# Adaptive-modulation columns: PE transposes with a vector-engine reduction in place of selector matmuls

A Trainium2 kernel in raw Bass, reviewed for correctness before it was run.

## The reference

~~~python
import jax, jax.numpy as jnp
from jax import lax
import numpy as np
D_MODEL = 1024
BATCH = 1
SEQ = 128
DEPTH = 1
DEC_BATCH = 1
DEC_SEQ = 256
PAST_LEN = 128
GRID_W = 64
D_MIX = D_MODEL
D_RNN = D_MIX // 2
D_FOURIER = D_MIX - D_RNN
RNN_HEADS = 8
RNN_HEAD_DIM = D_RNN // RNN_HEADS
CONV_W = 4
CONV_LEFT = 2
RG_C = 8.0
FOURIER_GROUPS = 4
FOURIER_GROUP_DIM = D_FOURIER // FOURIER_GROUPS
D_IN = 2 * D_RNN + D_FOURIER
N_GROUPS = 4
EXPERTS_PER_GROUP = 4
N_EXPERTS = N_GROUPS * EXPERTS_PER_GROUP
TOP_K = 2
D_EXPERT = D_MODEL // 2
ALPHA = (2.0 * DEPTH) ** 0.25
BETA = (8.0 * DEPTH) ** -0.25
LN_EPS = 1e-5
N_MOD = 6
kernel_name = "hybrid_rglru_fnet_hmoe_flow_step"
def layer_norm(x, g, b):
    xf = x.astype(jnp.float32)
    mu = jnp.mean(xf, axis=-1, keepdims=True)
    var = jnp.mean(jnp.square(xf - mu), axis=-1, keepdims=True)
    y = (xf - mu) * lax.rsqrt(var + LN_EPS)
    return (y * g.astype(jnp.float32) + b.astype(jnp.float32)).astype(x.dtype)
def pos_embed_2d(n, d, dtype):
    rows = n // GRID_W
    r = jnp.repeat(jnp.arange(rows, dtype=jnp.float32), GRID_W)
    col = jnp.tile(jnp.arange(GRID_W, dtype=jnp.float32), rows)
    q = d // 4
    freqs = 1.0 / (10000.0 ** (jnp.arange(q, dtype=jnp.float32) / q))
    ar = r[:, None] * freqs[None]
    ac = col[:, None] * freqs[None]
    emb = jnp.concatenate([jnp.sin(ar), jnp.cos(ar), jnp.sin(ac), jnp.cos(ac)], axis=-1)
    return emb.astype(dtype)
def centred_conv(x, w, b):
    n = x.shape[1]
    xp = jnp.pad(x, ((0, 0), (CONV_LEFT, CONV_W - 1 - CONV_LEFT), (0, 0)))
    out = xp[:, 0:n] * w[0]
    for k in range(1, CONV_W):
        out = out + xp[:, k:k + n] * w[k]
    return out + b
def block_diag(x, w, b):
    bsz, n, _ = x.shape
    xh = x.reshape(bsz, n, RNN_HEADS, RNN_HEAD_DIM)
    y = jnp.einsum('bnhi,hij->bnhj', xh, w).reshape(bsz, n, D_RNN)
    return y + b
def _lin_combine(left, right):
    a1, b1 = left
    a2, b2 = right
    return a1 * a2, a2 * b1 + b2
def rglru_scan(x, wa, ba, wi, bi, lam, h0, reverse):
    xf = x.astype(jnp.float32)
    r = jax.nn.sigmoid(block_diag(x, wa, ba).astype(jnp.float32))
    i = jax.nn.sigmoid(block_diag(x, wi, bi).astype(jnp.float32))
    log_a = -RG_C * r * jax.nn.softplus(-lam.astype(jnp.float32))
    a = jnp.exp(log_a)
    mult = jnp.sqrt(-jnp.expm1(2.0 * log_a))
    bt = mult * i * xf
    h0f = h0.astype(jnp.float32)
    if reverse:
        bt = bt.at[:, -1].add(a[:, -1] * h0f)
    else:
        bt = bt.at[:, 0].add(a[:, 0] * h0f)
    _, h = lax.associative_scan(_lin_combine, (a, bt), axis=1, reverse=reverse)
    final = h[:, 0] if reverse else h[:, -1]
    return h.astype(x.dtype), final.astype(x.dtype)
def rglru_bidir(x, wa, ba, wi, bi, lam, h0):
    hf, sf = rglru_scan(x, wa[0], ba[0], wi[0], bi[0], lam[0], h0[:, 0], False)
    hb, sb = rglru_scan(x, wa[1], ba[1], wi[1], bi[1], lam[1], h0[:, 1], True)
    return hf + hb, jnp.stack([sf, sb], axis=1)
def fourier_mix(x, w, b):
    bsz, n, _ = x.shape
    xg = x.reshape(bsz, n, FOURIER_GROUPS, FOURIER_GROUP_DIM).astype(jnp.float32)
    f = jnp.fft.fft2(xg, axes=(1, 3), norm='ortho').real.astype(x.dtype)
    y = jnp.einsum('bngi,gij->bngj', f, w).reshape(bsz, n, D_FOURIER)
    return y + b
def hier_moe(h, wg, bg, we, be, w_gate, w_up, w_down):
    bsz, n, d = h.shape
    t = h.reshape(bsz * n, d)
    ntok = t.shape[0]
    pg = jax.nn.softmax((t @ wg + bg).astype(jnp.float32), axis=-1)
    g = jnp.argmax(pg, axis=-1)
    p_top = jnp.take_along_axis(pg, g[:, None], axis=-1)
    le = (t @ we + be).astype(jnp.float32).reshape(ntok, N_GROUPS, EXPERTS_PER_GROUP)
    le_g = jnp.take_along_axis(le, g[:, None, None], axis=1)[:, 0]
    pe = jax.nn.softmax(le_g, axis=-1)
    v, idx = lax.top_k(pe, TOP_K)
    v = v / jnp.sum(v, axis=-1, keepdims=True)
    w_k = p_top * v
    eidx = g[:, None] * EXPERTS_PER_GROUP + idx
    comb = jnp.sum(jax.nn.one_hot(eidx, N_EXPERTS, dtype=jnp.float32) * w_k[..., None], axis=1)
    hg = jnp.einsum('td,edf->tef', t, w_gate)
    hu = jnp.einsum('td,edf->tef', t, w_up)
    hid = jax.nn.silu(hg) * hu * comb[..., None].astype(t.dtype)
    out = jnp.einsum('tef,efd->td', hid, w_down)
    return out.reshape(bsz, n, d)
def trunk_layer(x, mod, h0, p):
    sh1, sc1, g1, sh2, sc2, g2 = [mod[:, k, None, :] for k in range(N_MOD)]
    h = x * (1.0 + sc1) + sh1
    u = h @ p['w_in']
    xr = u[..., :D_RNN]
    gr = u[..., D_RNN:2 * D_RNN]
    xf = u[..., 2 * D_RNN:]
    xr = centred_conv(xr, p['conv_w'], p['conv_b'])
    yr, states = rglru_bidir(xr, p['rg_wa'], p['rg_ba'], p['rg_wi'], p['rg_bi'], p['rg_lam'], h0)
    yr = yr * jax.nn.gelu(gr)
    yf = fourier_mix(xf, p['fn_w'], p['fn_b'])
    mix = jnp.concatenate([yr, yf], axis=-1) @ p['w_out']
    x = layer_norm(ALPHA * x + g1 * mix, p['ln1_g'], p['ln1_b'])
    h2 = x * (1.0 + sc2) + sh2
    y2 = hier_moe(h2, p['router_g_w'], p['router_g_b'], p['router_e_w'], p['router_e_b'],
                  p['ex_w_gate'], p['ex_w_up'], p['ex_w_down'])
    x = layer_norm(ALPHA * x + g2 * y2, p['ln2_g'], p['ln2_b'])
    return x, states
def setup_inputs(seed: int = 0) -> dict:
    key = jax.random.key(seed)
    ks = jax.random.split(key, 40)
    f32 = jnp.float32
    def nrm(k, shape, s):
        return jax.random.normal(k, shape, f32) * s
    lam_u = jax.random.uniform(ks[13], (DEPTH, 2, D_RNN), f32, 0.9, 0.999)
    return {
        'x_prompt': nrm(ks[0], (BATCH, SEQ, D_MODEL), 1.0),
        'x_sample': nrm(ks[1], (DEC_BATCH, DEC_SEQ, D_MODEL), 1.0),
        'state_rglru': nrm(ks[2], (DEC_BATCH, DEPTH, 2, D_RNN), 0.5),
        'c': nrm(ks[3], (DEC_BATCH, D_MODEL), 1.0),
        'c_ctx': nrm(ks[4], (D_MODEL,), 1.0),
        'ln_in_g': 1.0 + nrm(ks[5], (D_MODEL,), 0.02),
        'ln_in_b': nrm(ks[6], (D_MODEL,), 0.02),
        'w_ada': nrm(ks[7], (DEPTH, D_MODEL, N_MOD * D_MODEL), 0.5 * D_MODEL ** -0.5),
        'b_ada': nrm(ks[8], (DEPTH, N_MOD * D_MODEL), 0.02),
        'w_in': nrm(ks[9], (DEPTH, D_MODEL, D_IN), D_MODEL ** -0.5),
        'conv_w': nrm(ks[10], (DEPTH, CONV_W, D_RNN), CONV_W ** -0.5),
        'conv_b': nrm(ks[11], (DEPTH, D_RNN), 0.02),
        'rg_wa': nrm(ks[12], (DEPTH, 2, RNN_HEADS, RNN_HEAD_DIM, RNN_HEAD_DIM), RNN_HEAD_DIM ** -0.5),
        'rg_ba': nrm(ks[14], (DEPTH, 2, D_RNN), 0.02),
        'rg_wi': nrm(ks[15], (DEPTH, 2, RNN_HEADS, RNN_HEAD_DIM, RNN_HEAD_DIM), RNN_HEAD_DIM ** -0.5),
        'rg_bi': nrm(ks[16], (DEPTH, 2, D_RNN), 0.02),
        'rg_lam': jnp.log(lam_u) - jnp.log1p(-lam_u),
        'fn_w': nrm(ks[17], (DEPTH, FOURIER_GROUPS, FOURIER_GROUP_DIM, FOURIER_GROUP_DIM), FOURIER_GROUP_DIM ** -0.5),
        'fn_b': nrm(ks[18], (DEPTH, D_FOURIER), 0.02),
        'w_out': nrm(ks[19], (DEPTH, D_MIX, D_MODEL), BETA * D_MIX ** -0.5),
        'ln1_g': 1.0 + nrm(ks[20], (DEPTH, D_MODEL), 0.02),
        'ln1_b': nrm(ks[21], (DEPTH, D_MODEL), 0.02),
        'router_g_w': nrm(ks[22], (DEPTH, D_MODEL, N_GROUPS), D_MODEL ** -0.5),
        'router_g_b': nrm(ks[23], (DEPTH, N_GROUPS), 0.01),
        'router_e_w': nrm(ks[24], (DEPTH, D_MODEL, N_EXPERTS), D_MODEL ** -0.5),
        'router_e_b': nrm(ks[25], (DEPTH, N_EXPERTS), 0.01),
        'ex_w_gate': nrm(ks[26], (DEPTH, N_EXPERTS, D_MODEL, D_EXPERT), D_MODEL ** -0.5),
        'ex_w_up': nrm(ks[27], (DEPTH, N_EXPERTS, D_MODEL, D_EXPERT), D_MODEL ** -0.5),
        'ex_w_down': nrm(ks[28], (DEPTH, N_EXPERTS, D_EXPERT, D_MODEL), BETA * D_EXPERT ** -0.5),
        'ln2_g': 1.0 + nrm(ks[29], (DEPTH, D_MODEL), 0.02),
        'ln2_b': nrm(ks[30], (DEPTH, D_MODEL), 0.02),
    }
def reference(x_prompt, x_sample, state_rglru, c, c_ctx, ln_in_g, ln_in_b, w_ada, b_ada, w_in,
              conv_w, conv_b, rg_wa, rg_ba, rg_wi, rg_bi, rg_lam, fn_w, fn_b, w_out, ln1_g, ln1_b,
              router_g_w, router_g_b, router_e_w, router_e_b, ex_w_gate, ex_w_up, ex_w_down,
              ln2_g, ln2_b):
    n_lat = x_sample.shape[1]
    xp = layer_norm(x_prompt, ln_in_g, ln_in_b)
    xs = layer_norm(x_sample + pos_embed_2d(n_lat, D_MODEL, x_sample.dtype)[None], ln_in_g, ln_in_b)
    silu_c = jax.nn.silu(c)
    silu_ctx = jax.nn.silu(c_ctx)[None]
    new_states = []
    for l in range(DEPTH):
        p = {
            'w_in': w_in[l], 'conv_w': conv_w[l], 'conv_b': conv_b[l],
            'rg_wa': rg_wa[l], 'rg_ba': rg_ba[l], 'rg_wi': rg_wi[l], 'rg_bi': rg_bi[l], 'rg_lam': rg_lam[l],
            'fn_w': fn_w[l], 'fn_b': fn_b[l], 'w_out': w_out[l], 'ln1_g': ln1_g[l], 'ln1_b': ln1_b[l],
            'router_g_w': router_g_w[l], 'router_g_b': router_g_b[l],
            'router_e_w': router_e_w[l], 'router_e_b': router_e_b[l],
            'ex_w_gate': ex_w_gate[l], 'ex_w_up': ex_w_up[l], 'ex_w_down': ex_w_down[l],
            'ln2_g': ln2_g[l], 'ln2_b': ln2_b[l],
        }
        mod_ctx = (silu_ctx @ w_ada[l] + b_ada[l]).reshape(1, N_MOD, D_MODEL)
        mod_lat = (silu_c @ w_ada[l] + b_ada[l]).reshape(-1, N_MOD, D_MODEL)
        h0_ctx = jnp.zeros((xp.shape[0], 2, D_RNN), xp.dtype)
        xp, st_ctx = trunk_layer(xp, mod_ctx, h0_ctx, p)
        new_states.append(st_ctx)
        xs, _ = trunk_layer(xs, mod_lat, state_rglru[:, l], p)
    new_state_rglru = jnp.stack(new_states, axis=1)
    return (xp, xs, new_state_rglru)
_drawn_inputs = setup_inputs
def setup_inputs(seed=0):
    import zlib
    import numpy as np
    out = dict(_drawn_inputs(seed))
    spreads = {}
    factors = {'state_rglru': 6.233,
     'rg_ba': 8.0,
     'rg_bi': 6.576,
     'fn_b': 25.2,
     'ln1_g': 2.905,
     'ln1_b': 2.694,
     'router_g_b': 21.77,
     'router_e_b': 41.8,
     'ln2_g': 8.628,
     'ln2_b': 8.138}
    for name, (base, spread) in spreads.items():
        noise = np.random.default_rng([zlib.crc32(name.encode()), seed]).standard_normal(out[name].shape)
        drawn = base * np.exp(spread * noise) if base else spread * noise
        out[name] = __import__('jax').numpy.asarray(drawn.astype(out[name].dtype))
    for name, factor in factors.items():
        out[name] = (out[name] * factor).astype(out[name].dtype)
    return out
~~~

## The kernel before

This version passed the check below.

Parts that the change does not touch are left out, as marked.

~~~python
from contextlib import ExitStack
import numpy as np
import concourse.bass as bass
from concourse import mybir
F32 = mybir.dt.float32
F32R = mybir.dt.float32r
BF16 = mybir.dt.bfloat16
I32 = mybir.dt.int32
ALU = mybir.AluOpType
ACT = mybir.ActivationFunctionType
AX = mybir.AxisListType
P = 128
D = 1024
KD = D // P
SEQ = 128
LAT = 256
TOK = SEQ + LAT
NT = TOK // P
DR = D // 2
CR = DR // P
FG = 4
NE = 16
NG = 4
EPG = NE // NG
FE = D // 2
KF = FE // P
GRID_W = 64
ALPHA = 2.0 ** 0.25
LN_EPS = 1e-5
W = SEQ + 3 + LAT + 1
TC = [0, SEQ + 3, SEQ + 3 + P]
SEG = [(0, SEQ), (SEQ + 3, LAT)]
SEGC = [(0, SEQ), (SEQ, LAT)]
XW = W + 3
UNIT = 4096
RING = 6
SLOTS = 7
NP1 = 17
HALF = P // 2
CAP = P
PASSES = TOK // CAP
NSLOT = 2 * TOK
HS = NSLOT // 2
XCOL = NSLOT + CAP
NU = 3 * NE
LAST = NE - 1
G2_AT = NE - 3
WROW_AT = 4
C_ID = 0
C_COD16 = 128
C_COD4 = C_COD16 + 16
C_SUM = C_COD4 + 4
C_LG = C_SUM + 2
C_ROW = C_LG + NG + NE
C_SEG = C_ROW + 4
C_IOTA = C_SEG + 3 * NE
NCONST = C_IOTA + NSLOT
F_CH, F_CTX, F_LAT = 0, 256, 384
F_TRI = F_LAT + 2 * LAT
NDFT = F_TRI + 2 * P
A_C, A_CTX, A_BADA, A_LNG, A_LNB, A_CW, A_CB, A_L1G, A_L1B, NA = 0, 8, 16, 64, 72, 80, 96, 100, 108, 116
B_BA, B_BI, B_LAM, B_ST, B_FB, NB = 0, 8, 16, 24, 32, 36
SH1, SC1, G1, SH2, SC2, G2 = range(6)
def constants():
# ... lines 65 to 75 left out
    for q in range(NG + NE):
        c[q::32, C_LG + q] = 1
    def dft(n):
        a = 2 * np.pi * (np.outer(np.arange(n), np.arange(n)) % n) / n
        return np.cos(a) / np.sqrt(n), np.sin(a) / np.sqrt(n)
    f = np.zeros((P, NDFT), np.float32)
    co, si = dft(P)
# ... lines 83 to 85 left out
    f[:, F_CTX:F_CTX + P] = np.concatenate([co[:SEQ // 2 + 1], -si[1:SEQ // 2]])
    co, si = dft(LAT)
    f[:, F_LAT:F_LAT + 2 * LAT] = np.concatenate([co[:P], np.concatenate([co[P:P + 1], -si[1:P]])], axis=1)
    q = D // 4
    freqs = (1.0 / (10000.0 ** (np.arange(q, dtype=np.float32) / q))).astype(np.float32)
    r = np.repeat(np.arange(LAT // GRID_W, dtype=np.float32), GRID_W)[:, None] * freqs[None]
    k = np.tile(np.arange(GRID_W, dtype=np.float32), LAT // GRID_W)[:, None] * freqs[None]
    pos = np.concatenate([np.sin(r), np.cos(r), np.sin(k), np.cos(k)], axis=-1).astype(np.float32)
    return c, f, pos
def build(nc, t):
    ctx = ExitStack()
    with ctx:
        def sem(name):
            return ctx.enter_context(nc.semaphore(name))
        def at(name, off, shape, dt=F32):
            return nc.alloc_sbuf_tensor_at(name, shape, dt, offset=off)
        base = (nc._sbuf_addr_for_side("left") + 31) // 32 * 32
        RB = UNIT * 4
        ring = [at(f"ring{s}", base + s * RB, [P, UNIT]) for s in range(RING)]
        o = base + RING * RB
        xn = at("xn", o, [P, NT, D])
        o += NT * D * 4
        place = [o]
        def keep(name, shape, dt=F32):
            n = int(np.prod(shape[1:])) * (2 if dt == BF16 else 4)
            n = (n + 31) // 32 * 32
            place[0] += n
            return at(name, place[0] - n, shape, dt)
        cst = keep("cst", [P, NCONST])
        tri_ones = keep("tri_ones", [P, 2, P], BF16)
        marks16 = keep("marks16", [P, NT, NE], BF16)
        before16 = keep("before16", [P, NT, NE], BF16)
        modT = keep("modT", [P, 6 * KD, 2])
        mrow = keep("mrow", [P, 512])
        cols = keep("cols", [P, NA + NB])
        cond = keep("cond", [P, KD, 2])
        cond32 = keep("cond32", [P, KD, 38])
        cmod = keep("cmod", [P, 2, KD, 2])
        bga = keep("bga", [P, 16])
        spl = keep("spl", [P, 6, 8])
        stat = keep("stat", [P, NT, 16])
        stin = keep("stin", [P, 16])
        small = keep("small", [P, 8])
        pw = keep("pw", [P, 2, NT])
        wk = keep("wk", [P, 2, NT])
        comb = keep("comb", [P, NT, NE])
        totoff = keep("totoff", [P, 2, NE])
        io = keep("io", [P, 1 + PASSES, NE])
        wl = keep("wl", [P, 2])
        wacc = keep("wacc", [P, 2])
        cnt = keep("cnt", [P, 1 + NE + PASSES * NE], I32)
        wr = keep("wr", [P, KD, 32])
        rb = keep("rb", [P, NG + NE])
        lg = keep("lg", [P, NT, NG + NE])
        router0 = place[0]
        rt = keep("rt", [P, 8, NT, NE])
        rs = keep("rs", [P, 12, NT])
        seltmp = at("seltmp", router0, [P, TOK])
        A0 = place[0]
        tts3 = at("tts3", A0 + 6144, [P, NT, D])
        tts = [tts3[:, i, :] for i in range(NT)]
        h2T = at("h2T", A0 + 18432, [P, KD, TOK])
        h2H = at("h2H", A0 + 30720, [P, NT, D], F32R)
        h2L = at("h2L", A0 + 43008, [P, NT, D], F32R)
        B0 = A0 + 39296
        rows0 = A0 + 55296
        wrow = cst[:, C_IOTA:C_IOTA + NSLOT].rearrange("p (q n) -> p q n", q=2)
        end = rows0 + 8 * D * 4
        assert end <= base + nc.sbuf_bytes_remaining
# ... lines 155 to 182 left out
        Z = at("Z", o, [P, 2, TOK]); o += 2 * TOK * 4
# ... lines 184 to 193 left out
        pos = at("pos", o, [P, 2, D])
        o += max(3 * 4 * W * 4, 2 * D * 4)
        xc = at("xc", o, [P, CR, W]); o += CR * W * 4
        xpad = at("xpad", o, [P, CR, XW + 1])
# ... lines 198 to 205 left out
        PS = ctx.enter_context(nc.psum_tensor("PS", [P, 8, 512], F32))
        s = {n: sem(n) for n in (
            "const_in iota_in rowA_in rowB_in lnin_in wbd_in smallw_in ln1_in ln2_in rtr_in cols_ps "
            "cols_sb cond_done zeroed ln_xhat xT_ps xT_sb mrow_sb modT_ps mod_sb h_done win_ps win_sb "
            "conv_done gate_ps gate_act rec_v mult_done q_done ta_done sq_done scan_done gelu_t gelu_th "
            "gelu_done yr_done maps_ps maps_sb fold_done z_ps z_sb f_ps yf_sb row_ps row_sb mix_ps x1n "
# ... lines 212 to 223 left out
        def unit3(buf, n=512):
            return buf[:, :].rearrange("p (k n) -> p k n", n=n)
        def need(eng, name, value):
            if isinstance(value, int) and value <= 0:
                return
            eng.wait_ge(s[name], value)
        def p1_loaded(eng, u):
# ... lines 231 to 241 left out
        WIN_UNIT = [2, 5, 6]
        used_before = {RING: 1, RING + 1: 2, RING + 2: 5, RING + 3: 5}
        GATE_WITHIN = {5: 1, 6: 3, 10: 5, 11: 7}
        GATE_AFTER = {4: 0, 5: 2, 9: 4, 10: 6}
        ADA = [(SH1, 0), (SC1, 0), (SH1, 1), (SC1, 1), (G1, 0), (G1, 1), (SH2, 0), (SH2, 1), (SC2, 0), (SC2, 1),
               (G2, 0), (G2, 1)]
        ADA_GROUPS = [(0,), (1,), (2, 3), (4, 5), (6, 7, 8, 9), (10, 11)]
        ADA_BANK = [6, 6, 4, 5, 4, 3]
        GROUP_OF = {n: g for g, group in enumerate(ADA_GROUPS) for n in group}
        ADA_UNIT = [0, 1, 3, 4, 7, 8, 9, 10, 11, 12, 15, 16]
        ADA_COUNT = [1, 2, 3, 4, 8, 9, 10, 11, 12, 13, 16, 17]
        experts = [
            t["ex_w_gate"][0].rearrange("e (k p) n -> p e k n", p=P),
            t["ex_w_up"][0].rearrange("e (k p) n -> p e k n", p=P),
            t["ex_w_down"][0].rearrange("e (k p) n -> p e k n", p=P),
        ]
        ring_base = [sum(1 for u in range(NP1) if (u + 1) % RING == k) if k < RING else 0 for k in range(SLOTS)]
        def unit(e, j):
            if j < 2:
                return j if e == 0 else 3 * e - 1 + j
            return min(3 * e + 4, NU - 1)
        order = sorted((unit(e, j), e, j) for e in range(NE) for j in range(3))
        def loaded(eng, v):
            eng.wait_ge(ring_in[v % SLOTS], 16 * (ring_base[v % SLOTS] + v // SLOTS + 1))
        def weights(v, n=512):
            return unit3(ring[v % SLOTS], n)
        def used(eng, v):
            need(eng, "unit_used", v + 1)
        def tokens_of(eng, e):
            return eng.value_load(cnt[0:1, 1 + e:2 + e], min_val=0, max_val=TOK)
        def fork(eng, n, few, many):
            with eng.If(n > HALF):
                many()
            with eng.Else():
                few()
        def most_of(eng):
            return eng.value_load(cnt[0:1, 0:1], min_val=0, max_val=TOK)
        def overflow(eng, most, body):
            with eng.If(most > CAP):
                with eng.Fori(1, PASSES) as pb:
                    with eng.If(most > pb * CAP):
                        with eng.Fori(0, NE) as e:
                            body(pb * NE + e - NE, pb, e)
        def ada_base(g):
            return sum(8 * len(group) for group in ADA_GROUPS[:g])
        def c_banks(e, i):
            return (3, 5, 0)[i] if e >= LAST - 1 else 5
        def y_bank(e):
            return 0 if e == LAST else 3
        def y_parts(e):
            return (yh2, yl2) if e == LAST else (yh, yl)
        @block.sync
        def _(sp):
            for i in range(NT):
                tokens = t["x_prompt"][0] if i == 0 else t["x_sample"][0, (i - 1) * P:i * P]
                sp.dma_start(xn[:, i, :], tokens).then_inc(x_in[i], 16)
                if i > 0:
                    sp.dma_start(pos[:, i - 1, :], t["pos"][(i - 1) * P:i * P]).then_inc(pos_in[i - 1], 16)
            for u, (src, c0) in enumerate(p1_units):
                if u >= RING:
                    sp.wait_ge(s["p1_used"], used_before.get(u, u + 1 - RING))
                sp.dma_start(unit3(ring[(u + 1) % RING]), src[:, :, c0:c0 + 512]).then_inc(ring_in[(u + 1) % RING], 16)
                if u == 6:
                    sp.wait_ge(s["zeroed"], 1)
                    for gi, n in enumerate(("rg_wa", "rg_wi")):
                        for h in range(2):
                            sp.dma_start(wbd[64 * h:64 * h + 64, 8 * gi:8 * gi + 8, 64 * h:64 * h + 64],
                                         t[n][0].rearrange("d (c q) i j -> q i (d c) j", q=2)[h]).then_inc(s["wbd_in"], 16)
                    sp.dma_start(fnw[:, :, :], t["fn_w"][0].rearrange("g i j -> i g j")).then_inc(s["smallw_in"], 16)
                    sp.dma_start(dft[:, :], t["dft"]).then_inc(s["smallw_in"], 16)
                if u == 12:
                    sp.dma_start(cst[:, C_IOTA:], t["const"][:, C_IOTA:]).then_inc(s["iota_in"], 16)
            for v, e, j in order:
                if v < RING:
                    sp.wait_ge(s["p1_used"], NP1 + 1 - RING + v)
                elif v < SLOTS:
                    sp.wait_ge(s["x1_done"], NT)
                else:
# ... lines 320 to 338 left out
        def _(act):
# ... lines 340 to 348 left out
            act.dma_start(rowA[0:NA, :], t["colsA"]).then_inc(s["rowA_in"], 16)
            act.dma_start(cst[:, 0:C_IOTA], t["const"][:, 0:C_IOTA]).then_inc(s["const_in"], 16)
            act.dma_start(rowB[0:NB, :], t["colsB"]).then_inc(s["rowB_in"], 16)
            root(0)
            act.wait_ge(s["cols_sb"], 1)
            for q, c0 in enumerate((A_CTX, A_C)):
                act.activation(cond[:, :, q], cols[:, c0:c0 + KD], ACT.Exp, scale=-1.0).then_inc(s["cond_done"], 1)
            act.activation(spl[:, 0, :], cols[:, NA + B_LAM:NA + B_LAM + 8], ACT.Abs).then_inc(s["act_step"], 1)
            n_step[0] += 1
            act.wait_ge(s["act_step"], n_step[0])
            act.activation(spl[:, 1, :], spl[:, 0, :], ACT.Exp, scale=-1.0).then_inc(s["cond_done"], 1)
            def ada_rows(g):
                act.wait_ge(s["p1_used"], ADA_COUNT[ADA_GROUPS[g][-1]])
                need(act, "modT_ps", g)
                act.copy(mrow[:, :], PS[:, ADA_BANK[g], :]).then_inc(s["mrow_sb"], 1)
            def x_cols(i):
                if i == 0:
                    act.wait_ge(s["zeroed"], 3)
                for hf in range(2):
                    act.wait_ge(s["xT_ps"], 2 * i + hf + 1)
                    act.copy(hT[:, 4 * hf:4 * hf + 4, TC[i]:TC[i] + P],
                             PS[:, 2 * i + hf, :].rearrange("p (k n) -> p k n", n=P)).then_inc(s["xT_sb"], 1)
            root(1)
            x_cols(0)
# ... lines 373 to 439 left out
            act.wait_ge(s["row_ps"], 1)
            act.wait_ge(s["modT_ps"], 5)
            act.copy(mrow[0:KD, 0:2 * P], PS[0:KD, 6, 0:2 * P]).then_inc(s["row_sb"], 1)
            act.wait_ge(s["row_sb"], 1)
            act.dma_start(t["row_scratch"][0:2].rearrange("r (k n) -> k r n", n=P),
                          mrow[0:KD, 0:2 * P].rearrange("k (r n) -> k r n", n=P)).then_inc(s["g1_out"], 16)
            act.wait_ge(s["g1_out"], 16)
            act.dma_start(rows[:, 0:2, :].rearrange("p a d -> p (a d)"),
                          t["row_scratch"][0:2].rearrange("a d -> (a d)").partition_broadcast(P)).then_inc(s["g1_in"], 16)
            act.wait_ge(s["row_ps"], 2)
            act.copy(mrow[0:KD, :], PS[0:KD, 6, :]).then_inc(s["row_sb"], 1)
            act.wait_ge(s["row_sb"], 2)
            act.dma_start(t["row_scratch"][2:6].rearrange("r (k n) -> k r n", n=P),
                          mrow[0:KD, :].rearrange("k (r n) -> k r n", n=P)).then_inc(s["mod2_out"], 16)
            act.wait_ge(s["yf_sb"], FG)
            act.wait_ge(s["mod2_out"], 16)
# ... lines 456 to 471 left out
            def logit_copies(i):
                act.wait_ge(s["lgp_ps"], i + 1)
                act.copy(mrow[:, i * P:(i + 1) * P], PS[:, 6 + i % 2, i * P:(i + 1) * P]).then_inc(s["lgp_sb"], 1)
            root(NT + 1)
            h2_copies(0)
            h2_copies(1)
            act.wait_ge(s["modT_ps"], 5)
            logit_copies(0)
            logit_copies(1)
# ... lines 481 to 544 left out
            def y_out(e):
# ... lines 546 to 554 left out
                if e < LAST - 1:
                    fork(act, counts[e],
                         lambda: act.copy(dst[:, 0:512], PS[:, 3, :]).then_inc(s["yh_done"], 1),
                         lambda: act.copy(dst[:, :], both).then_inc(s["yh_done"], 1))
                    return
                act.wait_ge(s["wsum_b"], e - LAST + 2)
                w = wl[:, e % 2:e % 2 + 1]
# ... lines 562 to 622 left out
        def _(dve):
# ... lines 624 to 653 left out
            dve.tensor_copy(cols[:, :], PS[:, 0, 0:NA + NB]).then_inc(s["cols_sb"], 1)
            dve.wait_ge(s["cols_sb"], 1)
            token_var(1)
            dve.wait_ge(s["cond_done"], 3)
            link(dve.tensor_scalar(cond[:, :, :], cond[:, :, :], 1.0, None, ALU.add))
            link(dve.reciprocal(cond[:, :, :], cond[:, :, :]))
            for q, c0 in enumerate((A_CTX, A_C)):
                dve.tensor_tensor(cond[:, :, q], cond[:, :, q], cols[:, c0:c0 + KD], ALU.mult).then_inc(s["cond_done"], 1)
            dve.wait_ge(s["zeroed"], 3)
            dve.wait_ge(s["cond_done"], 5)
            dve.tensor_copy(cond32[:, :, 6:8], cond[:, :, :]).then_inc(s["cond_done"], 1)
            token_norm(1)
            token_var(2)
            token_norm(2)
            def rates():
                dve.tensor_scalar(bga[:, :], cols[:, NA + B_BA:NA + B_BA + 16], 0.5, None, ALU.mult)\
                    .then_inc(s["cond_done"], 1)
                z, w, w2, acc = spl[:, 1, :], spl[:, 2, :], spl[:, 3, :], spl[:, 4, :]
                link(dve.tensor_scalar(w, z, 2.0, None, ALU.add))
                link(dve.reciprocal(w, w))
                link(dve.tensor_tensor(w, w, z, ALU.mult))
                link(dve.tensor_tensor(w2, w, w, ALU.mult))
                link(dve.tensor_scalar(acc, w2, 1.0 / 17, 1.0 / 15, ALU.mult, ALU.add))
                for n in (13, 11, 9, 7, 5, 3, 1):
                    link(dve.tensor_tensor(acc, acc, w2, ALU.mult))
                    link(dve.tensor_scalar(acc, acc, 1.0 / n, None, ALU.add))
                link(dve.tensor_tensor(acc, acc, w, ALU.mult))
                link(dve.tensor_scalar(w, cols[:, NA + B_LAM:NA + B_LAM + 8], -1.0, 0.0, ALU.mult, ALU.max))
                link(dve.scalar_tensor_tensor(out=acc, in0=acc, scalar=2.0, in1=w, op0=ALU.mult, op1=ALU.add))
                dve.tensor_scalar(spl[:, 5, :], acc, -4.0, None, ALU.mult).then_inc(s["cond_done"], 1)
            def mod_out(n):
                c0 = ADA[n][0] * KD + 4 * ADA[n][1]
                g = GROUP_OF[n]
                b0, size, m = ada_base(g), len(ADA_GROUPS[g]), n - ADA_GROUPS[g][0]
                dve.wait_ge(s["modT_ps"], max(g + 1, 2))
                dve.tensor_tensor(modT[:, c0:c0 + 4, :],
                                  PS[:, 7, b0:b0 + 8 * size].rearrange("p (n g s) -> p n g s", g=size, s=2)[:, :, m, :],
                                  cols[:, A_BADA + c0:A_BADA + c0 + 4].unsqueeze(2).broadcast_to([P, 4, 2]),
                                  ALU.add).then_inc(s["mod_sb"], 1)
            def modulate(hf):
                mod_out(2 * hf)
                mod_out(2 * hf + 1)
                dve.wait_ge(s["mod_sb"], 2 * hf + 2)
                k0 = 4 * hf
                sc1 = cmod[:, 0, k0:k0 + 4]
                sh1 = cmod[:, 1, k0:k0 + 4]
                gcol = cols[:, A_LNG + k0:A_LNG + k0 + 4].unsqueeze(2).broadcast_to([P, 4, 2])
                bcol = cols[:, A_LNB + k0:A_LNB + k0 + 4].unsqueeze(2).broadcast_to([P, 4, 2])
                link(dve.tensor_scalar(sc1, modT[:, SC1 * KD + k0:SC1 * KD + k0 + 4, :], 1.0, None, ALU.add))
                link(dve.tensor_tensor(sh1, sc1, bcol, ALU.mult))
                link(dve.tensor_tensor(sh1, sh1, modT[:, SH1 * KD + k0:SH1 * KD + k0 + 4, :], ALU.add))
                link(dve.tensor_tensor(sc1, sc1, gcol, ALU.mult))
                dve.wait_ge(s["xT_sb"], 6)
                for k in range(k0, k0 + 4):
                    for q, (c0, n) in enumerate(SEG):
                        last = dve.tensor_scalar(hT[:, k, c0:c0 + n], hT[:, k, c0:c0 + n], cmod[:, 0, k, q:q + 1],
                                                 cmod[:, 1, k, q:q + 1], ALU.mult, ALU.add)
                    last.then_inc(s["h_done"], 1)
            modulate(0)
            rates()
            modulate(1)
            dve.wait_ge(s["zeroed"], 3)
            for c in range(CR):
                dve.wait_ge(s["win_sb"], c + 1)
                for k in range(4):
                    cw = cols[:, A_CW + 4 * k + c:A_CW + 4 * k + c + 1]
                    if k == 0:
                        link(dve.tensor_scalar(xc[:, c, :], xpad[:, c, 0:W], cw, cols[:, A_CB + c:A_CB + c + 1],
                                               ALU.mult, ALU.add))
                    elif k < 3:
# ... lines 724 to 728 left out
            def folds():
                dve.wait_ge(s["win_sb"], 8)
                dve.wait_ge(s["conv_done"], CR)
                dve.wait_ge(s["zeroed"], 4)
                for n, (c0, m) in enumerate(SEG):
                    o, h = (0, P)[n], m // 2
                    a_, b_ = xf[:, :, c0 + 1:c0 + h], xf[:, :, c0 + m - 1:c0 + h:-1]
                    step(dve.tensor_tensor(fold[:, :, o + 1:o + h], a_, b_, ALU.add))
                    step(dve.tensor_tensor(fold[:, :, o + h + 1:o + m], a_, b_, ALU.subtract))
                    step(dve.tensor_copy(fold[:, :, o:o + 1], xf[:, :, c0:c0 + 1]))
                    step(dve.tensor_copy(nyq[:, :, n * HALF:n * HALF + 1], xf[:, :, c0 + h:c0 + h + 1]))
                    step(dve.memset(fold[:, :, o + h:o + h + 1], 0.0))
                dve.wait_ge(s["dve_step"], n_step[0])
# ... lines 742 to 752 left out
            for b in range(2):
# ... lines 754 to 769 left out
                for it in range(4 * b, 4 * b + 4):
                    c, d = it // 2, it % 2
                    for n, (c0, m) in enumerate(SEG):
                        st = cols[:, NA + B_ST + 4 * d + c:NA + B_ST + 4 * d + c + 1] if n else 0.0
                        a_, b_, h_ = (v[:, c0:c0 + m] for v in (gtmp[:, 0, it % 4], gtmp[:, 1, it % 4], hfb[:, d]))
                        if d:
                            a_, b_, h_ = a_[:, ::-1], b_[:, ::-1], h_[:, ::-1]
# ... lines 777 to 784 left out
                    if d:
                        for c0, m in SEG:
                            link(dve.tensor_tensor(xc[:, c, c0:c0 + m], hfb[:, 0, c0:c0 + m], hfb[:, 1, c0:c0 + m],
                                                   ALU.add))
                    dve.wait_ge(s["state_done"], it + 1)
# ... lines 790 to 793 left out
            for c in range(CR):
                link(dve.scalar_tensor_tensor(out=gr[:, c, :], in0=xf[:, c, :], scalar=1.0, in1=gr[:, c, :],
                                              op0=ALU.add, op1=ALU.mult))
                for (c0, m), (k0, _) in zip(SEG, SEGC):
                    step(dve.scalar_tensor_tensor(out=mixT[:, c, k0:k0 + m], in0=xc[:, c, c0:c0 + m],
                                                  scalar=0.5, in1=gr[:, c, c0:c0 + m], op0=ALU.mult, op1=ALU.mult))
                dve.wait_ge(s["dve_step"], n_step[0])
                dve.nop().then_inc(s["yr_done"], 1)
# ... lines 802 to 806 left out
            dve.wait_ge(s["mod_sb"], 10)
            sc2 = modT[:, SC2 * KD:SC2 * KD + KD, :]
            sh2 = modT[:, SH2 * KD:SH2 * KD + KD, :]
            g1col = cols[:, A_L1G:A_L1G + KD].unsqueeze(2).broadcast_to([P, KD, 2])
            b1col = cols[:, A_L1B:A_L1B + KD].unsqueeze(2).broadcast_to([P, KD, 2])
# ... lines 812 to 862 left out
            def wide(v, n):
                return v.unsqueeze(2).broadcast_to([P, NT, n])
            def first_max(x, n, code, oh, mx, tmp):
                link(dve.tensor_reduce(mx, x, AX.X, ALU.max))
                link(dve.tensor_tensor(tmp, x, wide(mx, n), ALU.is_equal))
                cd = cst[:, code:code + n].unsqueeze(1).broadcast_to([P, NT, n])
                link(dve.tensor_tensor(tmp, tmp, cd, ALU.mult))
                link(dve.tensor_reduce(rs[:, 11, :], tmp, AX.X, ALU.max))
                link(dve.tensor_tensor(oh, cd, wide(rs[:, 11, :], n), ALU.is_equal))
            dve.wait_ge(s["st_ps"], 1)
# ... lines 873 to 887 left out
            dve.tensor_tensor(rs[:, 4, :], rs[:, 2, :], rs[:, 1, :], ALU.subtract).then_inc(s["assign_done"], 1)
            link(dve.tensor_tensor_scan(rt[:, 3].rearrange("p i e -> p (i e)"), cst[:, C_SEG:C_SEG + NT * NE],
                                        rt[:, 4].rearrange("p i e -> p (i e)"), 0.0, ALU.mult, ALU.add))
            dve.tensor_tensor(before16[:, :, :], rt[:, 3], rt[:, 4], ALU.subtract).then_inc(s["assign_done"], 1)
# ... lines 892 to 897 left out
            dve.wait_ge(s["dve_step"], n_step[0] - 1)
            step(dve.tensor_reduce(pw[:, 0, :], rt[:, 3], AX.X, ALU.add))
            step(dve.tensor_reduce(pw[:, 1, :], rt[:, 4], AX.X, ALU.add))
            dve.wait_ge(s["dve_step"], n_step[0])
            dve.nop().then_inc(s["pw_done"], 1)
            def pick(m):
                h, i = m // NT, m % NT
                need(dve, "sel_done", m - 1)
                dve.tensor_scalar(selA[:, m % 2, :], cst[:, C_IOTA + h * HS:C_IOTA + (h + 1) * HS], pw[:, 0, i:i + 1],
                                  None, ALU.is_equal).then_inc(s["selA_done"], 1)
            def pick2(m):
                h, i = m // NT, m % NT
                dve.wait_ge(s["selA_done"], m + 1)
                if m == 0:
                    dve.wait_ge(s["h2lo"], NT)
                    dve.wait_ge(s["h2T_ps"], NT)
                dve.scalar_tensor_tensor(out=sel[:, i, h * HS:(h + 1) * HS], in0=cst[:, C_IOTA + h * HS:C_IOTA + (h + 1) * HS],
                                         scalar=pw[:, 1, i:i + 1], in1=selA[:, m % 2, :], op0=ALU.is_equal, op1=ALU.add)\
                    .then_inc(s["sel_done"], 1)
# ... lines 917 to 996 left out
            def y_low(e):
# ... lines 998 to 1000 left out
                if e >= LAST - 1:
                    w = wl[:, e % 2:e % 2 + 1]
                    fork(dve, counts[e],
# ... lines 1004 to 1006 left out
                         lambda: dve.scalar_tensor_tensor(out=low[:, :], in0=PS[:, yb:yb + 2, :].rearrange("p a n -> p (a n)"),
                                                          scalar=w, in1=high[:, :].bitcast(F32), op0=ALU.mult,
                                                          op1=ALU.subtract).then_inc(s["yl_done"], 1))
                    return
                fork(dve, counts[e],
                     lambda: dve.tensor_tensor(low[:, 0:512], PS[:, 3, :], high[:, 0:512].bitcast(F32), ALU.subtract)
# ... lines 1013 to 1147 left out
            pool.wait_ge(s["lg_ps"], 1)
            pool.wait_ge(s["h2lo"], NT)
            pool.memset(xTa[:, :, NSLOT:], 0.0)
            pool.memset(xTb[:, :, NSLOT:], 0.0).then_inc(s["tail0"], 1)
            pool.wait_ge(s["sel_done"], 2 * NT)
            pool.wait_ge(s["ln1_in"], 32)
            for i in range(NT):
                pool.wait_ge(s["x1n"], i + 1)
                link(pool.tensor_tensor(xn[:, i, :], xn[:, i, :], rows[:, 6, :], ALU.mult))
                pool.tensor_tensor(xn[:, i, :], xn[:, i, :], rows[:, 7, :], ALU.add).then_inc(s["x1_done"], 1)
        @block.tensor
        def _(pe):
            ident = cst[:, C_ID:C_ID + P]
            pe.wait_ge(s["const_in"], 16)
            pe.wait_ge(s["rowA_in"], 16)
            pe.transpose(PS[:, 0, 0:NA], rowA[0:NA, :], cst[0:NA, C_ID:C_ID + NA])
            pe.wait_ge(s["rowB_in"], 16)
            pe.transpose(PS[:, 0, NA:NA + NB], rowB[0:NB, :], cst[0:NB, C_ID:C_ID + NB]).then_inc(s["cols_ps"], 1)
            def ada_sums(n, u):
                p1_loaded(pe, u)
                w = unit3(ring[(u + 1) % RING])
                g = GROUP_OF[n]
                first, last, m = ADA_GROUPS[g][0], ADA_GROUPS[g][-1], n - ADA_GROUPS[g][0]
                if n == 2:
                    pe.wait_ge(s["xT_sb"], 6)
                if n == first:
                    need(pe, "mrow_sb", g)
                for k in range(KD):
                    j = k % 4
                    mm = pe.matmul(PS[32 * j:32 * j + 32, ADA_BANK[g], :], cond32[:, k, 6 - 2 * m:38 - 2 * m], w[:, k, :],
                                   start=(n == first and k < 4), stop=(n == last and k >= 4))
                mm.then_inc(s["p1_used"], 1)
            def ada_cols(g):
                size, b0 = 2 * len(ADA_GROUPS[g]), ada_base(g)
                if g > 1:
                    pe.wait_ge(s["mod_sb"], ADA_GROUPS[g][0])
                pe.wait_ge(s["mrow_sb"], g + 1)
                for q in range(4):
                    mm = pe.matmul(PS[:, 7, b0 + q * size:b0 + (q + 1) * size], mrow[:, q * P:(q + 1) * P],
                                   cst[:, C_LG:C_LG + size], start=True, stop=True)
                mm.then_inc(s["modT_ps"], 1)
            pe.wait_ge(s["cond_done"], 6)
            def x_cols(i):
                pe.wait_ge(s["ln_xhat"], i + 1)
                if i == 0:
                    pe.wait_ge(s["cols_sb"], 1)
                for k in range(KD):
                    mm = pe.transpose(PS[:, 2 * i + k // 4, (k % 4) * P:(k % 4 + 1) * P], xn[:, i, k * P:(k + 1) * P], ident)
                    if k % 4 == 3:
                        mm.then_inc(s["xT_ps"], 1)
            x_cols(0)
            x_cols(1)
            ada_sums(0, 0)
            x_cols(2)
            ada_cols(0)
            ada_sums(1, 1)
            ada_cols(1)
            def gate(it):
                c, d = it // 2, it % 2
                pe.wait_ge(s["conv_done"], c + 1)
                if it == 0:
                    pe.wait_ge(s["wbd_in"], 64)
                    pe.wait_ge(s["mrow_sb"], 3)
                else:
                    pe.wait_ge(s["gate_act"], it)
                for gi in range(2):
                    mm = pe.matmul(PS[:, 4 + gi, 0:W], wbd[:, 8 * gi + 4 * d + c, :], xc[:, c, :],
                                   start=True, stop=True)
                mm.then_inc(s["gate_ps"], 1)
            def project(w, ks):
                wt = unit3(ring[(WIN_UNIT[w // 4] + 1) % RING])
                if ks[0] == 0:
                    if w % 4 == 0:
                        p1_loaded(pe, WIN_UNIT[w // 4])
                    if w < 4:
                        pe.wait_ge(s["xT_sb"], 6)
                    else:
                        pe.wait_ge(s["win_sb"], w - 3)
# ... lines 1226 to 1234 left out
            def chan_maps():
# ... lines 1236 to 1238 left out
                for h in range(2):
                    mm = pe.matmul(PS[:, 6 + h, :], dft[:, F_CH + h * P:F_CH + (h + 1) * P],
                                   fnw[:, :, :].rearrange("p g n -> p (g n)"), start=True, stop=True)
                mm.then_inc(s["maps_ps"], 1)
            def chan_dft(g):
# ... lines 1244 to 1249 left out
                co, si = (maps[:, h, g * P:(g + 1) * P] for h in range(2))
                pe.matmul(PS[0:HALF, b, 0:P], fold[:, g, 0:HALF], co, start=True, stop=True)
                pe.matmul(PS[HALF:P, b, 0:P], fold[:, g, HALF:P], si, start=True, stop=False)
                pe.matmul(PS[HALF:P, b, 0:P], nyq[:, g, 0:HALF], co, start=False, stop=True)
                pe.matmul(PS[:, b, P:2 * P], fold[:, g, P:2 * P], co, start=True, stop=True)
                pe.matmul(PS[:, b, 2 * P:3 * P], fold[:, g, 2 * P:3 * P], si, start=True, stop=False)
                pe.matmul(PS[:, b, 2 * P:3 * P], nyq[:, g, HALF:], co, start=False, stop=True).then_inc(s["z_ps"], 1)
            def pos_dft(g):
                pe.wait_ge(s["z_sb"], g + 1)
                z = Z[:, g % 2]
                pe.matmul(PS[:, g, 0:SEQ], z[:, 0:P], dft[:, F_CTX:F_CTX + P], start=True, stop=True)
                for m in range(2):
                    mm = pe.matmul(PS[:, g, SEQ:TOK], z[:, (1 + m) * P:(2 + m) * P],
# ... lines 1263 to 1292 left out
            for i in range(NT):
                for h in range(2):
                    if i == 0:
                        p1_loaded(pe, 13 + h)
                    for n, c in enumerate((4, 5, 6, 7, 0, 1, 2, 3)):
# ... lines 1298 to 1306 left out
                        if n == 3 and (i, h) == (0, 0):
                            pe.wait_ge(s["mod_sb"], 6)
                            for q in range(2):
                                mm = pe.transpose(PS[0:KD, 6, q * P:(q + 1) * P], modT[:, G1 * KD:(G1 + 1) * KD, q], ident)
                            mm.then_inc(s["row_ps"], 1)
                            ada_cols(4)
                        if n == KD - 1 and (i, h) == (0, 0):
                            pe.wait_ge(s["mod2_done"], 1)
                            pe.wait_ge(s["row_sb"], 1)
                            for m, (j, q) in enumerate(((SH2, 0), (SH2, 1), (SC2, 0), (SC2, 1))):
                                mm = pe.transpose(PS[0:KD, 6, m * P:(m + 1) * P], modT[:, j * KD:(j + 1) * KD, q], ident)
                            mm.then_inc(s["row_ps"], 1)
            def h2_cols(i):
                pe.wait_ge(s["h2_done"], i + 1)
                for k in range(KD):
                    mm = pe.transpose(PS[:, 2 * i + k // 4, (k % 4) * P:(k % 4 + 1) * P], tts[i][:, k * P:(k + 1) * P], ident)
                mm.then_inc(s["h2T_ps"], 1)
            def logit_parts(i):
# ... lines 1325 to 1330 left out
            def logits(i):
                pe.wait_ge(s["lgp_sb"], i + 1)
                return pe.matmul(PS[:, 0, 20 * i:20 * i + 20], mrow[:, i * P:(i + 1) * P], cst[:, C_LG:C_LG + 20],
                                 start=True, stop=True)
            pe.wait_ge(s["row_sb"], 2)
            h2_cols(0)
# ... lines 1337 to 1346 left out
            pe.wait_ge(s["state_done"], 8)
            pe.transpose(PS[0:8, 2, 128:256], stin[:, 0:8], ident).then_inc(s["st_ps"], 1)
            ada_sums(10, 15)
            ada_sums(11, 16)
# ... lines 1351 to 1383 left out
            for q in range(2):
                for i in range(NT):
                    mm = pe.matmul(PS[:, 2 + q, i * P:(i + 1) * P], pw[:, q, i:i + 1].broadcast_to([P, P]), ident,
                                   start=True, stop=True)
            mm.then_inc(s["prow_ps"], 1)
            for n in range(KD, 2 * KD):
# ... lines 1390 to 1563 left out
_INS = ["x_prompt", "x_sample", "w_ada", "w_in", "rg_wa", "rg_wi", "fn_w", "w_out", "router_g_w", "router_e_w",
        "router_g_b", "router_e_b", "ex_w_gate", "ex_w_up", "ex_w_down", "ln1_g", "ln1_b", "ln2_g", "ln2_b"]
_COLS_A = ["c", "c_ctx", "b_ada", "ln_in_g", "ln_in_b", "conv_w", "conv_b", "ln1_g", "ln1_b"]
_COLS_B = ["rg_ba", "rg_bi", "rg_lam", "state_rglru", "fn_b"]
def kernel(**inputs):
# ... lines 1569 to 1581 left out
    t = {n: nc.dram_tensor("in_" + n, a.shape, mybir.dt.from_np(a.dtype), kind="ExternalInput").ap()
         for n, a in arrays.items()}
    outs = {"y_prompt": (1, SEQ, D), "y_sample": (1, LAT, D), "new_state": (8, P)}
    for n, shape in outs.items():
        t[n] = nc.dram_tensor("out_" + n, shape, F32, kind="ExternalOutput").ap()
    t["row_scratch"] = nc.dram_tensor("row_scratch", (6, D), F32, kind="Internal").ap()
# ... lines 1588 to 1591 left out
~~~

## The change

The twelve modulation half-vectors are accumulated as rows in four 32-partition quadrants and must become per-channel columns. `ada_cols` now transposes the four 128-column blocks of `mrow` into one whole PSUM bank. The vector engine then adds the four quadrants with one `tensor_reduce` per group into a small `msum` tile, from which `mod_out` adds the bias. Group 1 goes to bank 0, so the first two groups no longer share a bank and `mod_out(0)` can start as soon as group 0 is ready.

~~~diff
--- before.py
+++ after.py
@@ -115,8 +115,9 @@
         tri_ones = keep("tri_ones", [P, 2, P], BF16)
         marks16 = keep("marks16", [P, NT, NE], BF16)
         before16 = keep("before16", [P, NT, NE], BF16)
         modT = keep("modT", [P, 6 * KD, 2])
+        msum = keep("msum", [P, 4, 8])
         mrow = keep("mrow", [P, 512])
         cols = keep("cols", [P, NA + NB])
         cond = keep("cond", [P, KD, 2])
         cond32 = keep("cond32", [P, KD, 38])
@@ -281,10 +282,9 @@
                 with eng.Fori(1, PASSES) as pb:
                     with eng.If(most > pb * CAP):
                         with eng.Fori(0, NE) as e:
                             body(pb * NE + e - NE, pb, e)
-        def ada_base(g):
-            return sum(8 * len(group) for group in ADA_GROUPS[:g])
+        COLS_BANK = [7, 0, 7, 7, 7, 7]
         def c_banks(e, i):
             return (3, 5, 0)[i] if e >= LAST - 1 else 5
         def y_bank(e):
             return 0 if e == LAST else 3
@@ -683,12 +683,15 @@
                 dve.tensor_scalar(spl[:, 5, :], acc, -4.0, None, ALU.mult).then_inc(s["cond_done"], 1)
             def mod_out(n):
                 c0 = ADA[n][0] * KD + 4 * ADA[n][1]
                 g = GROUP_OF[n]
-                b0, size, m = ada_base(g), len(ADA_GROUPS[g]), n - ADA_GROUPS[g][0]
-                dve.wait_ge(s["modT_ps"], max(g + 1, 2))
-                dve.tensor_tensor(modT[:, c0:c0 + 4, :],
-                                  PS[:, 7, b0:b0 + 8 * size].rearrange("p (n g s) -> p n g s", g=size, s=2)[:, :, m, :],
+                size, m = 2 * len(ADA_GROUPS[g]), n - ADA_GROUPS[g][0]
+                if m == 0:
+                    dve.wait_ge(s["modT_ps"], g + 1)
+                    link(dve.tensor_reduce(msum[:, :, 0:size],
+                                           PS[:, COLS_BANK[g], :].rearrange("p (q j r) -> p q r j", j=4, r=32)[:, :, 0:size, :],
+                                           AX.X, ALU.add))
+                dve.tensor_tensor(modT[:, c0:c0 + 4, :], msum[:, :, 2 * m:2 * m + 2],
                                   cols[:, A_BADA + c0:A_BADA + c0 + 4].unsqueeze(2).broadcast_to([P, 4, 2]),
                                   ALU.add).then_inc(s["mod_sb"], 1)
             def modulate(hf):
                 mod_out(2 * hf)
@@ -1177,15 +1180,15 @@
                     mm = pe.matmul(PS[32 * j:32 * j + 32, ADA_BANK[g], :], cond32[:, k, 6 - 2 * m:38 - 2 * m], w[:, k, :],
                                    start=(n == first and k < 4), stop=(n == last and k >= 4))
                 mm.then_inc(s["p1_used"], 1)
             def ada_cols(g):
-                size, b0 = 2 * len(ADA_GROUPS[g]), ada_base(g)
                 if g > 1:
                     pe.wait_ge(s["mod_sb"], ADA_GROUPS[g][0])
                 pe.wait_ge(s["mrow_sb"], g + 1)
+                if g == 1:
+                    pe.wait_ge(s["xT_sb"], 6)
                 for q in range(4):
-                    mm = pe.matmul(PS[:, 7, b0 + q * size:b0 + (q + 1) * size], mrow[:, q * P:(q + 1) * P],
-                                   cst[:, C_LG:C_LG + size], start=True, stop=True)
+                    mm = pe.transpose(PS[:, COLS_BANK[g], q * P:(q + 1) * P], mrow[:, q * P:(q + 1) * P], ident)
                 mm.then_inc(s["modT_ps"], 1)
             pe.wait_ge(s["cond_done"], 6)
             def x_cols(i):
                 pe.wait_ge(s["ln_xhat"], i + 1)
~~~

## The check

The check is the build for the chip, then a run in the instruction-level simulator with its race detector on. The run must end, and the outputs must be finite and agree with the reference within bounds. The ways it can end:

A. it passes
B. a data race: two accesses to the same memory (SBUF, PSUM or DRAM) that nothing orders, a PSUM bank conflict among them
C. a semaphore race: a wait that different increments can meet, or an increment or clear that is not ordered with a wait and can change what the wait sees
D. deadlock or hang: instructions wait on each other for ever, whether the build finds the cycle, the simulator stops, or the run times out
E. NaN or inf turns up in an output or on the way
F. wrong values: finite, but they differ from the reference by more than the check allows
G. a read of memory that was never written or still holds another tile's data, or an access out of bounds
H. the build refuses the kernel: no space, an operand or instruction that the hardware rules do not allow, or a check of the builder such as low-precision accumulation
I. the chip stops the program with an error

## The review, before the run

**Layout.** A transposed column is `q*128 + 32*j + r`. The view `"p (q j r) -> p q r j"` sliced to `0:size` is `[P, 4, size, 4]`, and `AX.X` sums over j. The stationary slice `6-2m:38-2m` puts the two conditions in rows 2m and 2m+1, and `msum[:, :, 2*m:2*m+2]` reads those. The largest group has four members, so size is 8 and fits `[P, 4, 8]`. All 128 rows of `mrow` are written, and every PSUM word the reduction reads has been transposed. fp32 in and out matches the existing `x_cols` transposes.

**Bank 7, groups 0, 2, 3, 4, 5.** Each group now overwrites all 512 columns. `pe.wait_ge(s["mod_sb"], ADA_GROUPS[g][0])` makes group g wait for every earlier `mod_out`, hence for the linked reductions that read the bank. `chan_maps` covers the whole bank, so its overlap with these writes is not new. `logit_parts(1)` uses columns 128:256, which were disjoint before. `logits` waits on `lgp_sb`, and the visible order puts those calls before `ada_sums(10, 15)`, so the copies should be out before group 5. The lines between are hidden.

**Bank 0, group 1.** The new `pe.wait_ge(s["xT_sb"], 6)` covers ACT's copies out of banks 0 to 5. The next writer should be `project`, which needs modulated `hT`. `h_done` follows both reductions in `modulate(0)`. The `h_done` wait itself is hidden, but data flow requires it.

**Deadlock.** `ada_sums(2, …)` already needed `xT_sb` at 6, and ACT's `ada_rows(2)` needs that unit. `ada_rows(2)`, ACT's first wait for group 1's transposes, therefore already comes after ACT's last x copy. The transposes that feed it come before `ada_cols(0)`. There is no cycle.

**Counts.** `modT_ps` still rises once per group and `mod_sb` once per `mod_out`. The six extra `link` calls advance `dve_step` and `n_step` together.

**`mrow`.** ACT overwrites it only after `need(act, "modT_ps", g)`, and that increment sits on the last transpose.

**`msum`, the least trusted place.** There is one buffer for six groups.
- Read after write is closed by `link(dve.tensor_reduce(...))`.
- Write after read is closed for g > 1: PE waits on `mod_sb`, and DVE then waits on `modT_ps`.
- From group 0 to group 1 that chain is missing. `mod_out(0)` ends with a `tensor_tensor` that reads `msum[:, :, 0:2]` and increments `mod_sb` without being waited for.
- `mod_out(1)` waits only for `modT_ps` at 2, then writes the same bytes. `ada_cols(1)` waits on `mrow_sb` at 2 and `xT_sb` at 6, neither of which depends on that `tensor_tensor`. The `mod_sb` wait in `modulate` comes after both calls.
- Only the engine's program order separates the two adjacent instructions. The Trainium skill's VectorE page says a drain is not a visibility fence, though it measures stale reads rather than this hazard.
- Elsewhere the kernel does appear to wait for such reuse: `pick` has `need(dve, "sel_done", m - 1)` before rewriting `selA`, and the `hfb` sum is linked before the next scan.

Whether the detector accepts program order for an overwrite decides the outcome. Waiting for `mod_sb` before the reduction, or separate slots for groups 0 and 1, would close it.

**Space.** `msum` adds 128 bytes. The declared tiles reach about 212,512 bytes past `base`. That fits 208 KiB (212,992) if little lies below `base`.

**Numerics.** A sum of four fp32 values replaces a 0/1 selector matmul, so the change is negligible.

Chances: A 41, B 44, C 1, D 2, E 1, F 5, G 1, H 5, I 0.
Forecast: B.

## The result

The version failed with a data race.

~~~text
RaceCondition: Single-core race (core 0)
WRITE(msum_61) without proper synchronization with prior op READ(msum_61) which is DVE instruction #28, but this WRITE is only synchronized with DVE instructions through #27.
Prior Instruction I-1794 : DVE TensorTensor wait:S[dve_step]>=17 out=[dt.float32@modT_60_set:[[96, 128], [1, 8]]] in=[dt.float32@msum_61_set:[[32, 128], [8, 4], [1, 2]], dt.float32@cols_63_set+16:[[152, 128], [1, 4], [0, 2]]] op=AluOpType.add  update:S[mod_sb]++1
Current Instruction I-1796 : DVE TensorReduce wait:S[modT_ps]>=2 out=[dt.float32@msum_61_set:[[32, 128], [8, 4], [1, 2]]] in=[dt.float32@PS_set:[[4096, 128], [128, 4], [1, 2], [32, 4]]] op=AluOpType.add axis=AxisListType.X  update:S[dve_step]++1
~~~

## The repair

A later version passed the same check. Against the failing version:

~~~diff
--- before.py
+++ after.py
@@ -681,18 +681,19 @@
                 link(dve.tensor_scalar(w, cols[:, NA + B_LAM:NA + B_LAM + 8], -1.0, 0.0, ALU.mult, ALU.max))
                 link(dve.scalar_tensor_tensor(out=acc, in0=acc, scalar=2.0, in1=w, op0=ALU.mult, op1=ALU.add))
                 dve.tensor_scalar(spl[:, 5, :], acc, -4.0, None, ALU.mult).then_inc(s["cond_done"], 1)
             def mod_out(n):
                 c0 = ADA[n][0] * KD + 4 * ADA[n][1]
                 g = GROUP_OF[n]
                 size, m = 2 * len(ADA_GROUPS[g]), n - ADA_GROUPS[g][0]
                 if m == 0:
                     dve.wait_ge(s["modT_ps"], g + 1)
+                    need(dve, "mod_sb", n)
                     link(dve.tensor_reduce(msum[:, :, 0:size],
                                            PS[:, COLS_BANK[g], :].rearrange("p (q j r) -> p q r j", j=4, r=32)[:, :, 0:size, :],
                                            AX.X, ALU.add))
                 dve.tensor_tensor(modT[:, c0:c0 + 4, :], msum[:, :, 2 * m:2 * m + 2],
                                   cols[:, A_BADA + c0:A_BADA + c0 + 4].unsqueeze(2).broadcast_to([P, 4, 2]),
                                   ALU.add).then_inc(s["mod_sb"], 1)
             def modulate(hf):
                 mod_out(2 * hf)
                 mod_out(2 * hf + 1)
~~~

## Why

**The lines at fault.** The change introduced `msum`, a single buffer that all six groups share. For the first member of each group, `mod_out` does the following:

- It waits with `dve.wait_ge(s["modT_ps"], g + 1)`.
- It overwrites `msum[:, :, 0:size]` with `link(dve.tensor_reduce(...))`.
- It reads `msum[:, :, 2 * m:2 * m + 2]` in a `tensor_tensor` that increments `mod_sb`.

The `link` orders the reduction before its own reader. In the failing version, nothing inside `mod_out` by itself orders that reader before the next group's reduction.

**Identifying the two instructions.** I-1794 reads `cols_63_set+16`. The code reads `cols` at `A_BADA + c0`, with `A_BADA` = 16, so `c0` = 0. Only `ADA[0]` = `(SH1, 0)` gives that value, so this is the add of `mod_out(0)`.

I-1796 waits on `S[modT_ps]>=2`, which is `g + 1` for g = 1. Its PSUM input starts at the beginning of `PS`, which is bank 0, and `COLS_BANK[1]` is 0. Its size is 2. This is the reduction of `mod_out(1)`.

**Order of events.** `modulate(0)` calls `mod_out(0)` and then `mod_out(1)`, and only afterwards waits with `dve.wait_ge(s["mod_sb"], 2 * hf + 2)`.

The reduction of group 1 therefore carries one condition, `modT_ps` at 2. That increment comes from `ada_cols(1)` on PE, which waits on `mrow_sb` at 2 and `xT_sb` at 6. Its guard `if g > 1` skips the `mod_sb` wait for this group. No step on that path depends on the add of `mod_out(0)`.

The message says the same: the read is DVE instruction #28 and the write is synchronized only through #27. The instruction before the add in code is group 0's reduction, which `link` has already waited for, so #27 fits that reduction. The overwrite is ordered after the earlier write of `msum` but not after the read between them. Program order on one engine did not count for the detector here.

The version before the change had no such hazard. Each `mod_out` read its own PSUM columns and wrote its own `modT` columns, and no later group rewrote what it had read.

**Why only this pair.** For g = 2 to 5, `ada_cols(g)` waits for `mod_sb` at `ADA_GROUPS[g][0]`, and DVE waits for the resulting `modT_ps`. The earlier adds are then ordered before the next reduction.

**The repair.** It adds one line, `need(dve, "mod_sb", n)`, before the reduction.

- For n = 0, `need` returns at once.
- For n = 1, it requires `mod_sb` at 1, which only the completed add of `mod_out(0)` supplies at that point. This is the missing edge.
- For n = 2, 4, 6 and 10, the value equals the one PE already waited for, so the line adds no new order.

The line cures the hazard rather than hiding it, because the overwrite now waits for its reader to complete. It adds no cycle: for n = 1 the increment comes from an earlier instruction of the same engine, and for the later groups PE already waited for the same count.

Nothing else changed. The passing run therefore also covers the transposes, the move of group 1 to bank 0, the full use of bank 7, the reduction view and the extra 128 bytes of `msum`.

**Not settled.** The failing version stopped at the race, so no output values of it are shown. Two slots of `msum` for groups 0 and 1 should also remove the pair (not run).

## On a chip

Harm on a chip is not shown. The Trainium skill's page "VectorE: DVE Perf Modes" measures stale reads when a Vector instruction reads what the previous one wrote without a wait, but it does not measure this reverse case, a write over bytes the previous instruction reads. If the overwrite did win, the first four `SH1` columns could silently take group 1's sums.

## The review in hindsight

The review chose the right letter and named the exact pair. The deciding step was to follow the reuse of `msum` group by group and find that "From group 0 to group 1 that chain is missing". It traced both waits of `ada_cols(1)` and noted that the `mod_sb` wait in `modulate` comes after both calls.

It left open whether the detector accepts program order for an overwrite, and so put B only three points above A. Its own evidence leaned further. `need(dve, "sel_done", m - 1)` in `pick` is a wait of the vector engine on its own increment, placed before it rewrites `selA`. That wait guards the same kind of hazard on the same engine.

The first cure it proposed, "Waiting for `mod_sb` before the reduction", is the repair that passed. The suspicions it closed about the layout, bank 0, bank 7, the counts and the space agree with the passing run, which left those lines as they were.

## What to carry to other kernels

When a change adds one scratch tile that is rewritten on each trip, check two edges: the write before its reader, and that reader before the next write. Two adjacent instructions on the vector engine still need the second edge, through a wait or an explicit drain, since the race detector did not accept program order. Trace the first reuse separately, because a guard such as `if g > 1` can supply the edge for every later trip and leave out only that one.
